# A change to a kernel

A Trainium2 kernel in Tile. Each change is traced through the code before it is run; then its result is given, and at the end why.

## The inputs

From the reference program:

~~~python
D_MODEL = 1024
BATCH = 1
SEQ = 512
DEPTH = 1
CHUNK = 64
MAX_STREAM_CHUNKS = 64
POOL_WINDOWS = (2, 4, 8, 16)
POOL_GROUPS = len(POOL_WINDOWS)
D_POOL = D_MODEL // 2
POOL_GW = D_POOL // POOL_GROUPS
D_CONV = D_MODEL // 2
CONV_WIDTH = 31
N_HEADS = 8
QK_NOPE = 64
QK_ROPE = 32
V_HEAD = 64
Q_LORA = 384
KV_LORA = 256
ROPE_THETA = 10000.0
Q_BLOCK = 128
N_BRANCH = 3
OFF_CONV = D_POOL
OFF_Q = OFF_CONV + 2 * D_CONV
OFF_KV = OFF_Q + Q_LORA
OFF_KR = OFF_KV + KV_LORA
OFF_GATE = OFF_KR + QK_ROPE
D_IN = OFF_GATE + N_BRANCH * D_MODEL
IN_SPLITS = (OFF_CONV, OFF_Q, OFF_KV, OFF_KR, OFF_GATE)
N_EXPERTS = 16
N_GROUPS = 4
EXPERTS_PER_GROUP = N_EXPERTS // N_GROUPS
TOPK_GROUPS = 1
TOP_K = 2
D_EXPERT = 512
MOE_BLOCK = 128
D_PLE = 256
DEEPNORM_ALPHA = (2 * DEPTH) ** 0.25
DEEPNORM_BETA = (8 * DEPTH) ** -0.25
LN_EPS = 1e-5
RMS_EPS = 1e-6
kernel_name = 'hybrid_pool_conv_mla_moe_deepnorm'
~~~

The reference program's inputs, by name, type and shape:

~~~text
x: float32 [1, 512, 1024]
p: float32 [1, 1, 512, 256]
positions: int32 [1, 512]
ln_in_g: float32 [1024]
ln_in_b: float32 [1024]
w_in: float32 [1, 1024, 5280]
b_gate: float32 [1, 3, 1024]
pool_w: float32 [1, 4, 128, 128]
pool_scale: float32 [1, 512]
pool_proj: float32 [1, 512, 1024]
conv_dw: float32 [1, 31, 512]
conv_b: float32 [1, 512]
conv_ln_g: float32 [1, 512]
conv_ln_b: float32 [1, 512]
conv_proj: float32 [1, 512, 1024]
q_norm_g: float32 [1, 384]
w_uq: float32 [1, 384, 768]
kv_norm_g: float32 [1, 256]
w_ukv: float32 [1, 256, 1024]
mla_proj: float32 [1, 512, 1024]
w_out: float32 [1, 1024, 1024]
ln1_g: float32 [1, 1024]
ln1_b: float32 [1, 1024]
w_router: float32 [1024, 16]
router_bias: float32 [16]
exp_w_up: float32 [1, 16, 1024, 1024]
exp_w_down: float32 [1, 16, 512, 1024]
ple_proj: float32 [1, 256, 1024]
ple_gate: float32 [1, 1024, 1024]
ln2_g: float32 [1, 1024]
ln2_b: float32 [1, 1024]
~~~

## The kernel

This version passes the check below. Parts that the changes do not touch are left out, as marked.

~~~python
import itertools
import math
from collections import deque
from contextlib import ExitStack
import concourse.bass as bass
import concourse.tile as tile
from concourse import mybir
from concourse._compat import with_exitstack
from concourse.masks import make_identity
F32 = mybir.dt.float32
F32R = mybir.dt.float32r
BF = mybir.dt.bfloat16
I32 = mybir.dt.int32
AF = mybir.ActivationFunctionType
OP = mybir.AluOpType
AX = mybir.AxisListType
PSUM = bass.MemoryType.PSUM
DRAM = bass.MemoryType.DRAM
P = 128
T = 512
D = 1024
KD = D // P
NT = T // P
NH = 8
E = 16
F = 512
CW = 31
ALPHA = 2.0 ** 0.25
LN_EPS = 1e-5
RMS_EPS = 1e-6
OFF_CONV = 512
OFF_Q = 1536
OFF_GATE = 2208
D_IN = 5280
PLO = (0, 240, 512)
HALF = 512
NEG = -1e30
NU = 13
NV = 10
NR = 8
NS = 7
# ... lines 42 to 44 left out
LA = 3
TAP_LAG = 3
GB_AT = 11
COUNT_AT = 9
FINAL = ('dp', 'dp', 'dp', 'dd')
def sl(i, n=P):
    return slice(i * n, (i + 1) * n)
@with_exitstack
def trunk_kernel(ctx: ExitStack, tc: tile.TileContext, a, out, dbg=None):
    nc = tc.nc
    dbg = dbg or {}
    def pool(stack, name, side="left", **kw):
        return stack.enter_context(tc.tile_pool(name=name, bufs=1, side=side, reuse_waits="tile", **kw))
    const = pool(ctx, "const")
    small = pool(ctx, "small")
    ring = pool(ctx, "ring")
# ... lines 61 to 63 left out
    pers = pool(ctx, "pers")
    gen = pool(mix, "gen")
    right = pool(mrg, "right", side="right")
    h_d = dram.tile([T, D], F32, name="h_d")
    h1_d = dram.tile([T, D], F32, name="h1_d")
    mg_d = dram.tile([D, T], F32, name="mg_d")
    th_d = dram.tile([D, T], F32, name="th_d")
    acc_d = dram.tile([T + P, D], F32, name="acc_d")
    def unit(name, shape, dt=F32R):
        return gen.tile([P] + list(shape), dt, name=name, tag="u", bufs=NU)
    def punit(name, shape, dt=F32R):
        return pers.tile([P] + list(shape), dt, name=name, tag="v", bufs=NV)
    def runit(name, shape, dt=F32R):
        return right.tile([P] + list(shape), dt, name=name, tag="r", bufs=NR)
    def wide(name, n=T, dt=F32):
        return gen.tile([P, n], dt, name=name, tag="s", bufs=NS)
    def keep2k(name, n=T, dt=F32):
        return gen.tile([P, n], dt, name=name, tag="zc", bufs=6)
    def tiny(name, n, bufs=3, dt=F32):
        return small.tile([P, n], dt, name=name, bufs=bufs)
    def acc(name):
        return psum.tile([P, 512], F32, name=name, tag="acc", bufs=4)
    def trp(name, dt=F32):
        return psum.tile([P, 512], dt, name=name, tag="tr", bufs=2)
    def rows(v, i0, n):
        return bass.AP(tensor=v.tensor, offset=v.offset + i0 * P, ap=[[P, n], [1, P]])
    def bcast(v, off, n):
        return bass.AP(tensor=v.tensor, offset=v.offset + off, ap=[[0, P], [1, n]])
    def tok(v, tt, n, w):
        return bass.AP(tensor=v.tensor, offset=v.offset + tt * P * w, ap=[[w, P], [1, n]])
    def wsrc(v, off, ld, nk, ncol):
        return bass.AP(tensor=v.tensor, offset=v.offset + off, ap=[[ld, P], [P * ld, nk], [1, ncol]])
    last_dve = [None]
    def split(raw, hi, lo, scale=None):
        if scale is None:
            nc.scalar.activation(hi, raw, AF.Copy)
            last_dve[0] = nc.vector.tensor_tensor(out=lo, in0=raw, in1=hi.bitcast(F32), op=OP.subtract)
        else:
            nc.scalar.activation(hi, raw, AF.Copy, scale=scale)
            last_dve[0] = nc.vector.scalar_tensor_tensor(out=lo, in0=raw, scalar=scale, in1=hi.bitcast(F32),
                                           op0=OP.mult, op1=OP.subtract)
    def mm3(o, lhs, rhs, first, last):
        nc.tensor.matmul(o, lhs[0], rhs[0], start=first, stop=False)
        nc.tensor.matmul(o, lhs[0], rhs[1], start=False, stop=False)
        nc.tensor.matmul(o, lhs[1], rhs[0], start=False, stop=last)
    ALL = slice(None)
    def pair(hl, *idx):
        return hl[0][idx], hl[1][idx]
    chunks = []
    ready, hls = {}, {}
    def want(key, name, off, ld, nk, ncol, alloc=None, gains=None):
        chunks.append((key, name, off, ld, nk, ncol, alloc, gains))
# ... lines 116 to 118 left out
    def raw_tile(key, shape):
        return gen.tile([P] + shape, F32, name="raw", tag="raw", bufs=3)
    def next_hl(nk, ncol):
        return [ring.tile([P, nk, ncol], F32R, name=n, tag=n, bufs=3) for n in ("whi", "wlo")]
    def emit_raw(i=None, alloc=None):
        i = len(raws) if i is None else i
        key, name, off, ld, nk, ncol = chunks[i][:6]
        pad = E if key[:2] == ("pg", 0) else 0
        raw = (alloc or raw_tile)(i, [nk, pad + ncol])
        if pad:
            nc.sync.dma_start(raw[:, :, :E], wsrc(a["w_router"], key[2] * 4 * P * E, E, nk, E))
        nc.sync.dma_start(raw[:, :, pad:], wsrc(a[name], off, ld, nk, ncol))
        raws[i] = raw
# ... lines 132 to 153 left out
    def take(key, ahead=2):
        i = next(i for i, c in enumerate(chunks) if c[0] == key)
        while emitted[0] < min(i + 1 + ahead, half_chunks):
            emit_chunk()
        while len(raws) < min(i + 4, half_chunks):
            emit_raw()
        return ready.pop(key)
    def junk(n):
        return gen.tile([P, D], BF, name="jk", tag="fa", bufs=1)[:, :n]
# ... lines 163 to 176 left out
    def norm_apply(x, g, b, stats, step, parts=1):
        for i in range(parts):
            c = sl(i, D // parts)
            nc.vector.scalar_tensor_tensor(out=x[:, c], in0=x[:, c], scalar=stats[step], in1=(g, b)[step][:, c],
                                           op0=(OP.add, OP.mult)[step], op1=(OP.mult, OP.add)[step])
    def load_gb(g, b, alloc, queue=nc.sync):
        r = []
        for n, v in (("lng", g), ("lnb", b)):
            t = alloc(n, [D], F32)
            queue.dma_start(t, bcast(v, 0, D))
            r.append(t)
        return r
    def dump(name, tt, src):
        if name in dbg:
            nc.gpsimd.dma_start(dbg[name][sl(tt), :], src)
    xt = []
    def load_x(tt):
        x = punit("xt", [D], F32)
        nc.sync.dma_start(x, tok(a["x"], tt, D, D))
        xt.append(x)
# ... lines 197 to 206 left out
    ident = const.tile([P, P], F32, name="ident")
    make_identity(nc, ident)
    def spin(n):
        if n:
            o = acc("spin")
            for i in range(n):
                nc.tensor.matmul(o, zb[:, :P], zb, start=True, stop=True)
    W = [int(w) for w in '21,1'.split(',')]
    spin(W[0])
    mhalf = const.tile([P, 8], F32, name="mhalf")
    nc.vector.memset(mhalf, -0.5)
    warm = small.tile([P, 1], F32, name="warm", bufs=1)
# ... lines 219 to 229 left out
    def want_qkv(hf):
        want(("uq", hf, 0), "w_uq", 384 * hf, 768, 2, 384, gains=[("q_norm_g", 0), ("q_norm_g", 1)])
        want(("uq", hf, 1), "w_uq", 384 * hf + 2 * P * 768, 768, 1, 384, gains=[("q_norm_g", 2)])
        if hf == 0:
            want_early("q")
        else:
            want_early1("q")
        want(("ukv", hf), "w_ukv", 512 * hf, D, 2, 512, gains=[("kv_norm_g", 0), ("kv_norm_g", 1)])
    EARLY = ['p2', 'q']
    def want_gate(br, m):
        want(("gl", br, m), "w_in", OFF_GATE + br * D + P * m, D_IN, KD, P)
    EARLY1 = []
    def want_early1(ev):
        for i, e in enumerate(EARLY1):
            if e == ev:
                want_gate(1, i)
    def want_early(ev):
        for i, e in enumerate(EARLY):
            if e == ev:
                want_gate(0, i)
    def want_gates(br, proj):
        n = (len(EARLY), len(EARLY1), 0)[br]
        for m in range(KD):
            if m + n < KD:
                want_gate(br, m + n)
            if proj and m % 2 == 0:
                want(("pj", br, m // 2), proj, P * m, D, 4, 256)
# ... lines 257 to 274 left out
    PLK = (4, 3)
    def want_ple(q):
        n = PLO[q + 1] - PLO[q]
        nk = PLK[q]
        for j in range((KD + nk - 1) // nk):
            want(("pg", q, j), "ple_gate", PLO[q] + nk * j * P * D, D, min(nk, KD - nk * j), n)
        want(("pp", q), "ple_proj", PLO[q], D, 2, n)
    def want_expert(part, e):
        nk = KD if part == "xu" else 4
        for k in range(nk):
            want((part, e, k), {"xu": "exp_w_up", "xd": "exp_w_down"}[part], (e * nk + k) * P * D, D, 1, D)
    def want_down(e):
        want_expert("xd", e)
# ... lines 288 to 296 left out
    def late_tile(nk, ncol):
        return [pers.tile([P, nk, ncol], F32R, name=n, tag="v", bufs=NV) for n in ("lhi", "llo")]
    want(("lp",), "ple_proj", HALF, D, 2, HALF, alloc=late_tile)
    for q in range(4):
        want(("lg", q), "ple_gate", HALF + 2 * q * P * D, D, 2, HALF, alloc=late_tile)
    N_LAST = 6
    for ch in 'w23':
# ... lines 304 to 307 left out
    def new_T(name, alloc):
        return [[alloc(f"{name}{s}{q}", [2, T]) for q in range(KD // 2)] for s in range(2)]
    def kT_of(hl, k, cols):
        return hl[0][k // 2][:, k % 2, cols], hl[1][k // 2][:, k % 2, cols]
    def transpose_split(src, tt, hl, banks):
        for q in range(4):
            pp = banks[q]("tp")
            for k in range(2):
                nc.tensor.transpose(pp[:, sl(k)], src[:, sl(2 * q + k)], ident)
            split(pp[:, :256].rearrange("p (k c) -> p k c", k=2), hl[0][q][:, :, sl(tt)], hl[1][q][:, :, sl(tt)])
    def w_in_tile(o, w, cols=ALL):
        for k in range(KD):
            mm3(o[:, cols], pair(w, ALL, k, ALL), kT_of(hT, k, cols), k == 0, k == KD - 1)
    first = {}
    def spare(name):
        return psum.tile([P, 512], F32, name=name, tag="sc", bufs=2)
    PM = 1
# ... lines 325 to 338 left out
    FC = [int(c) for c in '113']
# ... lines 340 to 343 left out
        tt = int(w[1])
# ... lines 345 to 361 left out
    vr = gen.tile([64, P], F32, name="vr", tag="s", bufs=NS)
# ... lines 363 to 370 left out
    dwr = gen.tile([32, 512], F32, name="dwr", tag="s", bufs=NS)
    nc.sync.dma_start(dwr[:CW, :], bass.AP(tensor=a["conv_dw"].tensor, offset=a["conv_dw"].offset,
                                              ap=[[512, CW], [1, 512]]))
    pos_i = gen.tile([P, NT], I32, name="pos_i", bufs=1)
    nc.sync.dma_start(pos_i, bass.AP(tensor=a["positions"].tensor, offset=a["positions"].offset,
                                       ap=[[1, P], [P, NT]]))
    vec = gen.tile([P, nvec], F32, name="vec", bufs=1)
# ... lines 378 to 380 left out
    vhalf = gen.tile([P, nvec], F32, name="vhalf", bufs=1)
    nc.vector.tensor_scalar(vhalf, vec, 0.5, None, op0=OP.mult)
    dw = gen.tile([P, 4, 32], F32, name="dw", bufs=1)
# ... lines 384 to 388 left out
    def vcol(name, i, half=False):
        c = vo[name] + i
        return (vhalf if half else vec)[:, c:c + 1]
    def conv_tile(key):
        if key in first:
            return first[key][0]
        ps = acc("c1")
        w_in_tile(ps, take(key))
        return ps
# ... lines 398 to 411 left out
    TN = [[int(c) for c in w] for w in '3642 2400 35967845 54468546 11 01201300'.split()]
    tap_it = taps()
    plan = []
    CN = 2
    def tap(n):
        plan.append((last_dve[0], n))
        if len(plan) > 3:
            do_tap()
    def do_tap():
        d, n = plan.pop(0)
        with tc.issue_after(d.ins):
            for _ in range(n):
                next(tap_it, None)
# ... lines 425 to 434 left out
        for tt in range(NT):
# ... lines 436 to 457 left out
    def zero_acc(zr):
        nc.gpsimd.memset(zr, 0.0)
        nc.gpsimd.dma_start(acc_d[sl(NT), :].rearrange("p (n c) -> p n c", n=2),
                            zr[:, None, :].to_broadcast([P, 2, 512]))
    zero_acc(wide("zr"))
    posf = gen.tile([P, NT], F32, name="posf", bufs=1)
    nc.vector.tensor_copy(posf, pos_i)
    invf = gen.tile([P, 16], F32, name="invf", bufs=1)
    for j in range(16):
        nc.gpsimd.memset(invf[:, j:j + 1], float(10000.0 ** (-j / 16.0)))
    angles = wide("angles").rearrange("p (s t i) -> p s t i", s=8, t=NT)
    ang = angles[:, 0]
    for tt in range(NT):
# ... lines 471 to 488 left out
    cos2 = gen.tile([P, NT, 2, 16], F32, name="cos2", bufs=1)
    sin2 = gen.tile([P, NT, 2, 16], F32, name="sin2", bufs=1)
# ... lines 491 to 494 left out
    def rope(o, x, tt, n):
        c = cos2[:, tt:tt + 1]
        s = sin2[:, tt:tt + 1]
        if n > 1:
            c = c.to_broadcast([P, n, 2, 16])
            s = s.to_broadcast([P, n, 2, 16])
        ta = gen.tile([P, n, 2, 16], F32, name="ropea", tag=f"ropea{n}", bufs=2)
        tb = gen.tile([P, n, 2, 16], F32, name="ropeb", tag=f"ropeb{n}", bufs=2)
        nc.vector.tensor_tensor(out=ta, in0=x, in1=c, op=OP.mult)
        nc.vector.tensor_tensor(out=tb, in0=x, in1=s, op=OP.mult)
        nc.vector.tensor_tensor(out=o[:, :, 0, :], in0=ta[:, :, 0, :], in1=tb[:, :, 1, :], op=OP.add)
        nc.vector.tensor_tensor(out=o[:, :, 1, :], in0=ta[:, :, 1, :], in1=tb[:, :, 0, :], op=OP.add)
    rcnt = gen.tile([P, 16], F32, name="rcnt", bufs=1)
# ... lines 508 to 513 left out
    krot = gen.tile([P, NT, 1, 2, 16], F32, name="krot", bufs=1)
# ... lines 515 to 535 left out
    def latents_T(tt, latq, latk):
        for k in range(5):
            pp = trp("tl")
            src = latq[:, sl(k)] if k < 3 else latk[:, sl(k - 3)]
            nc.tensor.transpose(pp[:, :P], src, ident)
            split(pp[:, :P], cT[k][:, 0, sl(tt)], cT[k][:, 1, sl(tt)])
    lat = latents(0)
    for tt in range(NT):
# ... lines 544 to 547 left out
    def gate(br, m):
        ps = acc("gl")
        w_in_tile(ps, take(("gl", br, m)))
        th = wide("th")
        nc.scalar.activation(th, ps, AF.Tanh, scale=0.5, bias=vcol("b_gate", br * KD + m, True))
        return th
    ths = {}
    def gate1(m):
        nc.gpsimd.dma_start(th_d[sl(m), :], gate(1, m))
    def early1(ev):
        for j, e in enumerate(EARLY1):
            if e == ev:
                gate1(j)
    def early(ev):
        for j, e in enumerate(EARLY):
            if e == ev:
                ths[j] = gate(0, j)
# ... lines 565 to 586 left out
    def pool_map(g):
        ps = acc("pg")
        mm3(ps, pair(pw, ALL, g, ALL), (mh[0][g // 2][:, g % 2, :], mh[1][g // 2][:, g % 2, :]), True, True)
        split(ps, pm[0][g // 2][:, g % 2, :], pm[1][g // 2][:, g % 2, :], vcol("pool_scale", g))
    QA = 1
    KVS = [int(c) for c in '']
    KR = 0
    PG = 2
# ... lines 595 to 602 left out
    def k_rope():
        pp = trp("tkr")
        for tt in range(NT):
            nc.tensor.transpose(pp[:32, sl(tt)], krot[:, tt].rearrange("p n s i -> p (n s i)"), ident)
        for j in range(2):
            split(pp[:32, None, :].to_broadcast([32, 2, T]), kT[j][0][64:96], kT[j][1][64:96])
# ... lines 609 to 612 left out
        def to_T(src, dst, tt):
            for j in range(2):
                pp = trp("tqk")
                for h in range(2):
                    nc.tensor.transpose(pp[:96, sl(h)], src[:, 2 * j + h, :], ident)
                split(pp[:96, :256].rearrange("p (h c) -> p h c", h=2), dst[j][0][:96, :, sl(tt)],
                      dst[j][1][:96, :, sl(tt)])
# ... lines 620 to 634 left out
        def k_heads(j):
            pk = acc("uk")
            for k in range(2):
                mm3(pk, pair(wkv, ALL, k, sl(j)), (cT[3 + k][:, 0, :], cT[3 + k][:, 1, :]), k == 0, k == 1)
            for h in range(2):
                split(pk[64 * h:64 * h + 64, :], kT[j][0][:64, h, :], kT[j][1][:64, h, :])
        def v_heads(tt):
            pv = acc("uv")[:, :256]
            for k in range(2):
                mm3(pv, (cT[3 + k][:, 0, sl(tt)], cT[3 + k][:, 1, sl(tt)]), pair(wkv, ALL, k, sl(1, 256)), k == 0, k == 1)
            for j in range(2):
                split(pv[:, sl(j)].rearrange("p (h c) -> p h c", h=2), v[j][:, tt, :, 0, :], v[j][:, tt, :, 1, :])
        for tt in range(NT):
# ... lines 648 to 662 left out
    def attend(t, h, qp):
# ... lines 664 to 668 left out
        if j == 0 and qp == 0:
            fas[h // 2] = gen.tile([P, T], F32, name="fa", tag="fa", bufs=1)
        fa = fas[h // 2]
        nk = 2 * qp + 2
        ph = [[gen.tile([P, 2, 256], F32R, name=f"pT{s}", tag="pt", bufs=5) for s in range(2)] for _ in range(qp + 1)]
        for s in range(2):
            nc.gpsimd.memset(ph[qp][s][:, 1, 0:P].bitcast(F32), 0.0)
        for qb in (2 * qp, 2 * qp + 1):
            n = P * (qb + 1)
            nn = max(n, 256)
            ps = psum.tile([P, 512], F32, name="sc", tag="sc", bufs=2)
# ... lines 680 to 697 left out
        po = psum.tile([P, 512], F32, name="po", tag="sc", bufs=2)
# ... lines 699 to 712 left out
    def project(br, m, src, th, part):
        if m % 2 == 0:
            wp[br] = take(("pj", br, m // 2))
        py = acc("y")
        for k in range(4):
            mm3(py, pair(wp[br], ALL, k, sl(m % 2)), (src(0, k), src(1, k)), k == 0, k == 3)
        nc.vector.scalar_tensor_tensor(out=th, in0=th, scalar=1.0, in1=py, op0=OP.add, op1=OP.mult)
        if part:
            pt_ = wide("part")
            nc.gpsimd.dma_start(pt_, mg_d[sl(m), :])
            nc.vector.tensor_tensor(out=th, in0=th, in1=pt_, op=OP.add)
# ... lines 724 to 774 left out
    def lunit(name, shape, dt=F32R):
        return moe.tile([P] + list(shape), dt, name=name, bufs=1)
    def wide(name, n=T, dt=F32):
        return moe.tile([P, n], dt, name=name, tag="s", bufs=4)
    def junk(n):
        return moe.tile([P, D], BF, name="jk", tag="s", bufs=4)[:, :n]
    def rt(n, *s, dt=F32):
        return moe.tile([P] + list(s), dt, name=n, bufs=1)
    raw_slots = deque([[pers, "v", NV, -1] for _ in range(NV)] + [[moe, "mr2", NR2, -1] for _ in range(NR2)])
    hl_slots = deque([(ring, ("whi", "wlo"), 3)] * 3 + [(moe, ("xhi", "xlo"), NP2)] * NP2)
    held = {"gb": True, "pg": True}
    late_raws = {next(i for i, c in enumerate(chunks) if c[0] == ("xu", 0, q)): t
                 for q, t in enumerate(("xe0", "xe1", "ae", "yb"))}
    def raw_free():
        i = raw_slots[0][3]
        return not held[i] if i in held else i < emitted[0]
    def raw_tile(owner, shape, dt=F32):
        slot = raw_slots[0]
        raw_slots.rotate(-1)
        slot[3] = owner
        return slot[0].tile([P] + shape, dt, name="raw", tag=slot[1], bufs=slot[2])
    def next_hl(nk, ncol):
        pl, tags, n = hl_slots[0]
        hl_slots.rotate(-1)
        return [pl.tile([P, nk, ncol], F32R, name=t, tag=t, bufs=n) for t in tags]
    def prefetch():
        while raw_free():
            i = next((i for i in range(emitted[0], len(chunks)) if i not in raws and i not in late_raws), None)
            if i is None:
                return
            if i == len(chunks) - N_LAST:
                for slot in [s_ for s_ in raw_slots if s_[1] == "v"]:
                    raw_slots.remove(slot)
                if not raw_free():
                    return
            emit_raw(i)
    def take(key, ahead=0):
        i = next(i for i, c in enumerate(chunks) if c[0] == key)
        advance(min(i + 1 + ahead, len(chunks)) - emitted[0])
        return ready.pop(key)
    def advance(n):
        for _ in range(n):
            emit_chunk()
            prefetch()
    def gather(si, xg):
        nc.gpsimd.indirect_dma_start(out=xg, out_offset=None, in_=h1_d[:, :],
                                     in_offset=bass.IndirectOffsetOnAxis(ap=si, axis=0),
                                     bounds_check=T - 1, oob_is_err=False)
        return xg
    first = emitted[0]
    while len(raws) < first + GB_AT:
        emit_raw()
    h1 = []
    for tt in range(NT):
        h1.append(resid.tile([P, D], F32, name=f"h1{tt}", bufs=1))
        nc.gpsimd.dma_start(h1[tt], h_d[sl(tt), :])
    gb1 = load_gb(a["ln1_g"], a["ln1_b"], lambda n, s_, dt: raw_tile("gb", s_))
    pg_hl = [raw_tile("pg", [4, PLO[1] + E], F32R) for _ in range(2)]
    pt = [wide(f"pt{j}").rearrange("p (t c) -> p t c", t=2) for j in range(2)]
    for j in range(2):
        nc.sync.dma_start(pt[j], bass.AP(tensor=a["p"].tensor, offset=a["p"].offset + j * 2 * P * 256,
                                         ap=[[256, P], [P * 256, 2], [1, 256]]))
    rbias = rt("rbias", E)
    nc.sync.dma_start(rbias, bcast(a["router_bias"], 0, E))
    prefetch()
    h1T = [lunit(f"h1T{s_}", [KD, T]) for s_ in range(2)]
    pT = [lunit(f"pT{s_}", [2, T]) for s_ in range(2)]
    desc = rt("desc", E)
    nc.gpsimd.iota(desc, pattern=[[-1, E]], base=E, channel_multiplier=0, allow_small_or_imprecise_dtypes=True)
    tri = rt("tri", P, dt=BF)
    nc.gpsimd.memset(tri, 1.0)
    nc.gpsimd.affine_select(out=tri, in_=tri, compare_op=OP.is_gt, fill=0.0, base=0, pattern=[[1, P]],
                            channel_multiplier=-1)
    ones = rt("ones", P, dt=BF)
    nc.gpsimd.memset(ones, 1.0)
    tokid = rt("tokid", NT)
    nc.gpsimd.iota(tokid, pattern=[[P, NT]], base=-T, channel_multiplier=1, allow_small_or_imprecise_dtypes=True)
    slotf = rt("slotf", P)
    nc.gpsimd.iota(slotf, pattern=[[1, P]], base=0, channel_multiplier=0, allow_small_or_imprecise_dtypes=True)
    trash = rt("trash", 1)
    nc.gpsimd.iota(trash, pattern=[[0, 1]], base=0, channel_multiplier=1, allow_small_or_imprecise_dtypes=True)
    ps = {}
    def w_out_tiles(n, q, tt, w):
        for k in range(2):
            mm3(ps[n, tt], kT_of(mT, 2 * q + k, sl(tt)), pair(w, ALL, k, ALL), q == 0 and k == 0, q == 3 and k == 1)
    s1 = rt("s1h", NT, 2)
    def w_out_done(n, tt):
        hr = h1[tt][:, sl(n, 512)]
        nc.vector.scalar_tensor_tensor(out=hr, in0=hr, scalar=ALPHA, in1=ps[n, tt], op0=OP.mult, op1=OP.add,
                                       accum_out=s1[:, tt, n:n + 1])
    for tt in range(NT):
        ps[0, tt] = acc("wo")
    for q in range(4):
        w = take(("wo", 0, q), LA)
        for tt in range(NT):
            w_out_tiles(0, q, tt, w)
        if q == 1:
            for k in range(2):
                pp = trp("pp")
                for tt in range(NT):
                    nc.tensor.transpose(pp[:, sl(tt)], pt[tt // 2][:, tt % 2, sl(k)], ident)
                nc.scalar.activation(pT[0][:, k, :], pp, AF.Copy, scale=0.5)
                nc.vector.scalar_tensor_tensor(out=pT[1][:, k, :], in0=pp, scalar=0.5, in1=pT[0][:, k, :].bitcast(F32),
                                               op0=OP.mult, op1=OP.subtract)
    for tt in range(NT):
        w_out_done(0, tt)
    w2 = [take(("wo", 1, q), 4 - q) for q in range(4)]
    aff = rt("aff", NT, E)
    def norm_sums(tt):
        w_out_done(1, tt)
        nm = tiny("nm", 1)
        nc.vector.tensor_scalar(nm, s1[:, tt, 0:1], s1[:, tt, 1:2], -1.0 / D, op0=OP.add, op1=OP.mult)
        return nm
    def norm_scale(tt, nm):
        s2 = tiny("s2", 1)
        nc.scalar.activation(junk(D), h1[tt], AF.Square, bias=nm, accum_out=s2)
        nc.vector.scalar_tensor_tensor(out=h1[tt], in0=h1[tt], scalar=nm, in1=gb1[0], op0=OP.add, op1=OP.mult)
        ve = tiny("ve", 1)
        nc.vector.tensor_scalar(ve, s2, 1.0 / D, LN_EPS, op0=OP.mult, op1=OP.add)
        rs = tiny("rs", 1)
        nc.gpsimd.tensor_tensor(out=rs, in0=ve, in1=mhalf[:, :1], op=OP.pow)
        return rs
    def norm_shift(tt, rs):
        nc.vector.scalar_tensor_tensor(out=h1[tt], in0=h1[tt], scalar=rs, in1=gb1[1], op0=OP.mult, op1=OP.add)
        nc.gpsimd.dma_start(h1_d[sl(tt), :], h1[tt])
        dump("h1", tt, h1[tt])
    def h1_T(tt, bank=trp):
        for q in range(2):
            pp = bank("tp")
            for k in range(4):
                nc.tensor.transpose(pp[:, sl(k)], h1[tt][:, sl(4 * q + k)], ident)
            split(pp.rearrange("p (k c) -> p k c", k=4), h1T[0][:, sl(q, 4), sl(tt)], h1T[1][:, sl(q, 4), sl(tt)])
    pw_ = {}
    pgs = {}
    def ple_gate(q, tt, k0=0, k1=KD):
        n = PLO[q + 1] - PLO[q] + (E if q == 0 else 0)
        if k0 == 0:
            pgs[q, tt] = acc("plg")[:, :n]
        for k in range(k0, k1):
            j, i = divmod(k, PLK[q])
            if ("pg", q, j) not in pw_:
                pw_["pg", q, j] = take(("pg", q, j))
            mm3(pgs[q, tt], (h1T[0][:, k, sl(tt)], h1T[1][:, k, sl(tt)]), pair(pw_["pg", q, j], ALL, i, ALL),
                k == 0, k == KD - 1)
    def ple_act(q, tt, th):
        pg = pgs[q, tt]
        if q == 0:
            nc.scalar.activation(aff[:, tt, :], pg[:, :E], AF.Tanh, scale=0.5)
            pg = pg[:, E:]
        nc.scalar.activation(th, pg, AF.Tanh, scale=0.5)
    def ple_proj(q, tt, pe):
        if ("pp", q) not in pw_:
            pw_["pp", q] = take(("pp", q))
        for k in range(2):
            mm3(pe, (pT[0][:, k, sl(tt)], pT[1][:, k, sl(tt)]), pair(pw_["pp", q], ALL, k, ALL), k == 0, k == 1)
    def ple_mm(q, tt, k0=0):
        ple_gate(q, tt, k0)
        n = PLO[q + 1] - PLO[q]
        th = moe.tile([P, n], F32, name="eth", bufs=3)
        ple_act(q, tt, th)
        pe = acc("pe") if q == 1 and tt < 2 else psum.tile([P, 512], F32, name="pe", tag="sc", bufs=2)
        ple_proj(q, tt, pe[:, :n])
        return q, tt, th, pe[:, :n]
    def ple_mul(th, pe):
        nc.vector.scalar_tensor_tensor(out=th, in0=th, scalar=1.0, in1=pe, op0=OP.add, op1=OP.mult)
    def ple_sum(q, tt, th):
        hr = h1[tt][:, PLO[q]:PLO[q + 1]]
        nc.vector.scalar_tensor_tensor(out=hr, in0=hr, scalar=ALPHA, in1=th, op0=OP.mult, op1=OP.add)
    def ple_add(q, tt, th, pe):
        ple_mul(th, pe)
        ple_sum(q, tt, th)
    def w_out_row(tt, qs):
        for q in qs:
            if q == 0:
                ps[1, tt] = psum.tile([P, 512], F32, name="wo", tag="sc", bufs=2)
            w_out_tiles(1, q, tt, w2[q])
    w_out_row(0, range(4))
    norm_shift(0, norm_scale(0, norm_sums(0)))
    w_out_row(1, range(4))
    sums = norm_sums(1)
    w_out_row(2, range(1))
    h1_T(0)
    norm_shift(1, norm_scale(1, sums))
    w_out_row(2, range(1, 4))
    w_out_row(3, range(1))
    sums = norm_sums(2)
    advance(1)
    h1_T(1)
    rs = norm_scale(2, sums)
    w_out_row(3, range(1, 4))
    sums = norm_sums(3)
    norm_shift(2, rs)
    rs = norm_scale(3, sums)
    mrg.close()
    moer = pool(ctx, "moer", side="right")
    raw_slots.extendleft([[moer, "mr3", NR3, -1] for _ in range(NR3)])
    for i, t in late_raws.items():
        emit_raw(i, lambda i, shape: moer.tile([P] + shape, F32, name="raw", tag=t, bufs=1))
    advance(1)
    norm_shift(3, rs)
    held["gb"] = False
    prefetch()
    th0 = [wide("th0").rearrange("p (t c) -> p t c", t=2)[:, :, :PLO[1]] for _ in range(2)]
    ple_gate(0, 0)
    ple_act(0, 0, th0[0][:, 0])
    h1_T(2, acc)
    ple_gate(0, 1, 0, 4)
    h1_T(3)
    ple_gate(0, 1, 4)
    ple_act(0, 1, th0[0][:, 1])
    advance(2)
    ple_gate(0, 2)
    ple_act(0, 2, th0[1][:, 0])
    ple_gate(0, 3)
    ple_act(0, 3, th0[1][:, 1])
    held["pg"] = False
    nc.vector.tensor_scalar(aff, aff, 1.0, 0.5, op0=OP.add, op1=OP.mult)
    sel = rt("sel", NT, E)
    nc.vector.tensor_tensor(out=sel, in0=aff, in1=rbias[:, None, :].to_broadcast([P, NT, E]), op=OP.add)
    s4 = sel.rearrange("p t (g e) -> p (t g) e", e=4)
    pr6 = rt("pr6", NT * 4, 6)
    nc.vector.tensor_tensor(out=pr6[:, :, 0:3], in0=s4[:, :, 0:3], in1=s4[:, :, 1:4], op=OP.add)
    nc.vector.tensor_tensor(out=pr6[:, :, 3:5], in0=s4[:, :, 0:2], in1=s4[:, :, 2:4], op=OP.add)
    nc.vector.tensor_tensor(out=pr6[:, :, 5:6], in0=s4[:, :, 0:1], in1=s4[:, :, 3:4], op=OP.add)
    gs = rt("gs", NT, 4)
    nc.vector.tensor_reduce(out=gs.rearrange("p t g -> p (t g)"), in_=pr6, axis=AX.X, op=OP.max)
    def first_max(v, n, name, o=None):
        mx = rt(name + "m", NT)
        nc.vector.tensor_reduce(out=mx, in_=v, axis=AX.X, op=OP.max)
        if o is None:
            o = rt(name, NT, n)
        nc.vector.tensor_tensor(out=o, in0=v, in1=mx[:, :, None].to_broadcast([P, NT, n]), op=OP.is_equal)
        nc.vector.tensor_tensor(out=o, in0=o, in1=desc[:, None, :n].to_broadcast([P, NT, n]), op=OP.mult)
        nc.vector.tensor_reduce(out=mx, in_=o, axis=AX.X, op=OP.max)
        nc.vector.tensor_tensor(out=o, in0=desc[:, None, :n].to_broadcast([P, NT, n]),
                                in1=mx[:, :, None].to_broadcast([P, NT, n]), op=OP.is_equal)
        return o
    kept = first_max(gs, 4, "keep")
    advance(1)
    pe0 = []
    for j in range(2):
        pe = psum.tile([P, 512], F32, name="pe0", tag="sc", bufs=2)
        pe0.append(pe.rearrange("p (t c) -> p t c", t=2)[:, :, :PLO[1]])
        for t2 in range(2):
            ple_proj(0, 2 * j + t2, pe0[j][:, t2])
    selm = rt("selm", NT, E)
    sm4 = selm.rearrange("p t (g e) -> p (t g) e", e=4)
    def per_expert(v):
        return v.rearrange("p t g -> p (t g)")[:, :, None].to_broadcast([P, NT * 4, 4])
    nc.vector.tensor_tensor(out=sm4, in0=s4, in1=per_expert(kept), op=OP.mult)
    off = rt("off", NT, 4)
    nc.vector.tensor_scalar(off, kept, 1.0, 1e30, op0=OP.subtract, op1=OP.mult)
    nc.vector.tensor_tensor(out=sm4, in0=sm4, in1=per_expert(off), op=OP.add)
    rv = [rt(f"rv{c}", NT, 3, E) for c in range(2)]
    oh = [rv[c][:, :, 2, :] for c in range(2)]
    first_max(selm, E, "oh0", oh[0])
    selm2 = rt("selm2", NT, E)
    nc.vector.scalar_tensor_tensor(out=selm2, in0=oh[0], scalar=-2e30, in1=selm, op0=OP.mult, op1=OP.add)
    first_max(selm2, E, "oh1", oh[1])
    ohb = rt("ohb", NT, E, dt=BF)
    nc.vector.tensor_tensor(out=ohb, in0=oh[0], in1=oh[1], op=OP.add)
    f0 = ple_mm(1, 0)
    ple_gate(1, 1)
    pps = trp("pos")
    for tt in range(NT):
        o = pps[:, sl(tt, E)]
        for t2 in range(tt + 1):
            nc.tensor.matmul(o, tri if t2 == tt else ones, ohb[:, t2, :], start=t2 == 0, stop=t2 == tt)
    wts = rt("wts", NT, 2)
    wsum = rt("wsum", NT)
    pk_ = rt("pk", NT, 2)
    prod = [rt(f"prod{c}", NT, E) for c in range(2)]
    for c in range(2):
        nc.vector.tensor_tensor(out=prod[c], in0=aff, in1=oh[c], op=OP.mult)
    for c in range(2):
        nc.vector.tensor_reduce(out=wts[:, :, c], in_=prod[c], axis=AX.X, op=OP.add)
    nc.vector.tensor_reduce(out=wsum, in_=wts, axis=AX.X, op=OP.add)
    for c in range(2):
        nc.vector.tensor_tensor(out=rv[c][:, :, 0, :], in0=oh[c], in1=tokid[:, :, None].to_broadcast([P, NT, E]),
                                op=OP.mult)
    nc.vector.reciprocal(wsum, wsum)
    pos = pps[:, :NT * E].rearrange("p (t e) -> p t e", t=NT)
    for c in range(2):
        nc.vector.tensor_tensor(out=prod[c], in0=pos, in1=oh[c], op=OP.mult)
    nc.vector.tensor_tensor(out=wts, in0=wts, in1=wsum[:, :, None].to_broadcast([P, NT, 2]), op=OP.mult)
    for c in range(2):
        nc.vector.tensor_reduce(out=pk_[:, :, c], in_=prod[c], axis=AX.X, op=OP.add)
    avs = []
    for c in range(2):
        nc.vector.tensor_tensor(out=rv[c][:, :, 1, :], in0=oh[c], in1=wts[:, :, c:c + 1].to_broadcast([P, NT, E]),
                                op=OP.mult)
        av = wide("av").rearrange("p (t s) -> p t s", t=NT)
        nc.vector.tensor_tensor(out=av, in0=slotf[:, None, :].to_broadcast([P, NT, P]),
                                in1=pk_[:, :, c:c + 1].to_broadcast([P, NT, P]), op=OP.is_equal)
        avs.append(av)
    for j in range(2):
        ple_mul(th0[j], pe0[j])
    f1 = ple_mm(1, 1, KD)
    ple_gate(1, 2, 0, 4)
    pslot = trp("slot")
    for c in range(2):
        for tt in range(NT):
            nc.tensor.matmul(pslot[:, :48], avs[c][:, tt, :], rv[c][:, tt].rearrange("p a e -> p (a e)"),
                             start=(c == 0 and tt == 0), stop=(c == 1 and tt == NT - 1))
    gidx = rt("gidx", E, dt=I32)
    nc.vector.tensor_scalar(gidx, pslot[:, :E], float(T), None, op0=OP.add)
    xg = moer.tile([P, D], F32, name="xg", tag="xg", bufs=1)
    nc.gpsimd.memset(xg, 0.0)
    gather(gidx[:, 0:1], xg)
    ple_add(*f0)
    f2 = ple_mm(1, 2, 4)
    ple_add(*f1)
    advance(1)
    for tt in range(NT):
        ple_sum(0, tt, th0[tt // 2][:, tt % 2])
    sv = rt("sv", 3, E)
    nc.vector.tensor_copy(sv.rearrange("p a e -> p (a e)"), pslot[:, :48])
    sif = rt("sif", E)
    nc.vector.tensor_scalar(sif, sv[:, 2, :], -1.0, 1.0, op0=OP.mult, op1=OP.add)
    nc.vector.scalar_tensor_tensor(out=sif, in0=sif, scalar=trash, in1=sv[:, 0, :], op0=OP.mult, op1=OP.add)
    sidx = rt("sidx", E, dt=I32)
    nc.vector.tensor_scalar(sidx, sif, float(T), None, op0=OP.add)
    ple_add(*f2)
    ple_gate(1, 3, 0, 4)
    advance(1)
    def gathered():
        return [moer.tile([P, KD, P], F32R, name=f"xe{s_}", tag=f"xe{s_}", bufs=1) for s_ in range(2)]
    def flip(xg, q, xe):
        pp = trp("tx")
        for k in range(4):
            nc.tensor.transpose(pp[:, sl(k)], xg[:, sl(4 * q + k)], ident)
        split(pp.rearrange("p (k c) -> p k c", k=4), xe[0][:, sl(q, 4), :], xe[1][:, sl(q, 4), :])
    def up_proj(xe, w_up, up, count):
        for _ in range(count):
            k, n, w = next(w_up)
            mm3(up[n], pair(xe, ALL, k, ALL), w, k == 0, k == KD - 1)
    def glu(up):
        s = wide("s")
        nc.scalar.activation(s, up[0], AF.Silu)
        nc.vector.tensor_tensor(out=s, in0=s, in1=up[1], op=OP.mult)
        return s
    def act_T(s, tag="ae"):
        pp = trp("ta")
        for k in range(4):
            nc.tensor.transpose(pp[:, sl(k)], s[:, sl(k)], ident)
        ae = moer.tile([P, 2, 4, P], F32R, name="ae", tag=tag, bufs=1)
        ae = [ae[:, s_] for s_ in range(2)]
        split(pp.rearrange("p (k c) -> p k c", k=4), ae[0], ae[1])
        return ae
    def down_proj(ae, w_dn):
        dn = [psum.tile([P, 512], F32, name="dn", tag="sc", bufs=2) for _ in range(2)]
        for k, n, w in w_dn:
            mm3(dn[n], pair(ae, ALL, k, ALL), w, k == 0, k == 3)
        return dn
    def scatter(dn, wt, si, tag="yb"):
        yb = moer.tile([P, D], F32, name="yb", tag=tag, bufs=1)
        for n in range(2):
            nc.scalar.activation(yb[:, sl(n, 512)], dn[n], AF.Copy, scale=wt)
        nc.gpsimd.indirect_dma_start(out=acc_d[:, :], out_offset=bass.IndirectOffsetOnAxis(ap=si, axis=0),
                                     in_=yb, in_offset=None, compute_op=OP.add)
    def stream(key, first, last, ahead=None):
        for k in range(first, last):
            w = take(key + (k,), ahead)
            for n in range(2):
                yield k, n, pair(w, ALL, 0, sl(n, 512))
    def row_stream(v, base, nk):
        for k in range(nk):
            raw = raw_tile(None, [2, 512])
            ix = small.tile([P, 1], I32, name="ix", bufs=4)
            nc.vector.tensor_scalar(ix, base, float(k * P), None, op0=OP.add)
            nc.gpsimd.indirect_dma_start(out=raw.rearrange("p n c -> p (n c)"), out_offset=None,
                                         in_=v.rearrange("l e k n -> (l e k) n"),
                                         in_offset=bass.IndirectOffsetOnAxis(ap=ix, axis=0))
            hl = next_hl(2, 512)
            split(raw, hl[0], hl[1])
            for n in range(2):
                yield k, n, pair(hl, ALL, n, ALL)
    def extra_block(i, cum, cume, eid, lane):
        def st(n, *s, dt=F32):
            return moe.tile([P] + list(s), dt, name=n, tag="x" + n, bufs=1)
        es = st("es", E)
        nc.vector.tensor_scalar(es, cum, float(i), None, op0=OP.is_le)
        le = st("le", E)
        nc.vector.tensor_scalar(le, cume, float(i), None, op0=OP.is_gt)
        nc.vector.tensor_tensor(out=es, in0=es, in1=le, op=OP.mult)
        eb = st("eb", 2, E)
        nc.vector.tensor_tensor(out=eb[:, 0, :], in0=es, in1=eid, op=OP.mult)
        nc.vector.tensor_scalar(eb[:, 1, :], cum, -1.0, float(i + 1), op0=OP.mult, op1=OP.add)
        nc.vector.tensor_tensor(out=eb[:, 1, :], in0=eb[:, 1, :], in1=es, op=OP.mult)
        er = st("er", 2)
        nc.vector.tensor_reduce(out=er, in_=eb, axis=AX.X, op=OP.add)
        shift = st("shift", 1)
        nc.vector.tensor_scalar(shift, er[:, 1:2], float(P), None, op0=OP.mult)
        pslot = trp("slot")
        for c in range(2):
            for tt in range(NT):
                hit = st("hit", E)
                nc.vector.tensor_tensor(out=hit, in0=oh[c][:, tt, :], in1=es, op=OP.mult)
                rv = st("rvx", 3)
                nc.vector.tensor_reduce(out=rv[:, 2:3], in_=hit, axis=AX.X, op=OP.add)
                nc.vector.tensor_tensor(out=rv[:, 0:1], in0=rv[:, 2:3], in1=tokid[:, tt:tt + 1], op=OP.mult)
                nc.vector.tensor_tensor(out=rv[:, 1:2], in0=rv[:, 2:3], in1=wts[:, tt, c:c + 1], op=OP.mult)
                sp = st("sp", 1)
                nc.vector.tensor_tensor(out=sp, in0=pk_[:, tt, c:c + 1], in1=shift, op=OP.subtract)
                av = wide("av")[:, :P]
                nc.vector.tensor_scalar(av, slotf, sp, None, op0=OP.is_equal)
                nc.tensor.matmul(pslot[:, :3], av, rv, start=(c == 0 and tt == 0), stop=(c == 1 and tt == NT - 1))
        sx = st("sx", 3)
        nc.vector.tensor_copy(sx, pslot[:, :3])
        sf = st("sf", 1)
        nc.vector.tensor_scalar(sf, sx[:, 2:3], -1.0, 1.0, op0=OP.mult, op1=OP.add)
        nc.vector.scalar_tensor_tensor(out=sf, in0=sf, scalar=trash, in1=sx[:, 0:1], op0=OP.mult, op1=OP.add)
        si = st("si", 1, dt=I32)
        nc.vector.tensor_scalar(si, sf, float(T), None, op0=OP.add)
        bu = st("bu", 1)
        nc.vector.tensor_scalar(bu, er[:, 0:1], float(D), lane, op0=OP.mult, op1=OP.add)
        bd = st("bd", 1)
        nc.vector.tensor_scalar(bd, er[:, 0:1], float(F), lane, op0=OP.mult, op1=OP.add)
        up = down_tiles()
        xg = raw_tile(None, [D])
        nc.gpsimd.memset(xg, 0.0)
        gather(si, xg)
        xe = gathered()
        for q in range(2):
            flip(xg, q, xe)
        up_proj(xe, row_stream(a["exp_w_up"], bu, KD), up, 2 * KD)
        scatter(down_proj(act_T(glu(up)), row_stream(a["exp_w_down"], bd, 4)), sx[:, 1:2], si, "xe0")
    def overflow(n_extra):
        with tc.If(n_extra > 0, label="extra"):
            eid = rt("eid", E)
            nc.gpsimd.iota(eid, pattern=[[1, E]], base=0, channel_multiplier=0, allow_small_or_imprecise_dtypes=True)
            lane = rt("lane", 1)
            nc.gpsimd.iota(lane, pattern=[[0, 1]], base=0, channel_multiplier=1, allow_small_or_imprecise_dtypes=True)
            cume = rt("cume", E)
            nc.vector.tensor_copy(cume[:, 0:1], over[:, 0:1])
            for j in range(1, E):
                nc.vector.tensor_tensor(out=cume[:, j:j + 1], in0=cume[:, j - 1:j], in1=over[:, j:j + 1], op=OP.add)
            cum = rt("cum", E)
            nc.vector.tensor_tensor(out=cum, in0=cume, in1=over, op=OP.subtract)
            for i in range(7):
                extra_block(i, cum, cume, eid, lane)
    def final_loads():
        for tt in range(NT):
            nc.sync.dma_start(h1[tt], acc_d[sl(tt), :])
    def up_part(e, half):
        if half == 0:
            ups[e] = [acc("up") for _ in range(2)]
        for q in range(2):
            k = 4 * half + 2 * q
            up_proj(xe, stream(("xu", e), k, k + 2, LA if e < E - 1 else 2), ups[e], 4)
            if half == 1 and e == 0:
                flip(xg, q, xe)
    def down_tiles(last=False):
        if last:
            return [acc("dn") for _ in range(2)]
        return [psum.tile([P, 512], F32, name="dn", tag="sc", bufs=2) for _ in range(2)]
    def down_part(dn, ae, e, k0, ahead):
        for k, n, w in stream(("xd", e), k0, k0 + 1, ahead):
            mm3(dn[n], pair(ae, ALL, k, ALL), w, k == 0, k == 3)
    def down(ae, e, tag="yb"):
        dn = down_tiles(e == E - 1)
        for k in range(4):
            down_part(dn, ae, e, k, LA)
        scatter(dn, sv[:, 1, e:e + 1], sidx[:, e:e + 1], tag)
    gb2 = []
    def last_downs(ae, s):
        dn = down_tiles()
        for k in range(4):
            down_part(dn, ae, E - 2, k, LA)
            if k == 1:
                ae2 = act_T(s, "xg")
        scatter(dn, sv[:, 1, E - 2:E - 1], sidx[:, E - 2:E - 1])
        assert len(raws) == len(chunks)
        down(ae2, E - 1, "xe0")
        advance(len(chunks) - emitted[0])
        tags = iter(("yb", "xg"))
        gb2.extend(load_gb(a["ln2_g"], a["ln2_b"],
                           lambda n, s_, dt: moer.tile([P] + s_, dt, name="lng2", tag=next(tags), bufs=1)))
    ups = {}
    xe = gathered()
    for q in range(2):
        flip(xg, q, xe)
    gather(gidx[:, 1:2], xg)
    ple_add(*ple_mm(1, 3, 4))
    up_part(0, 0)
    pcn = trp("cnt")
    for tt in range(NT):
        nc.tensor.matmul(pcn[:, :E], ones, ohb[:, tt, :], start=tt == 0, stop=tt == NT - 1)
    over = rt("over", E)
    nc.vector.tensor_scalar(over, pcn[:, :E], 128.0, None, op0=OP.is_gt)
    for j in (2, 3):
        nc.vector.scalar_tensor_tensor(out=over, in0=pcn[:, :E], scalar=128.0 * j, in1=over, op0=OP.is_gt, op1=OP.add)
    nov = rt("nov", 2)
    nc.vector.tensor_reduce(out=nov[:, 0:1], in_=over, axis=AX.X, op=OP.add)
    nc.vector.tensor_scalar(nov[:, 1:2], nov[:, 0:1], 1.0, None, op0=OP.min)
    novi = rt("novi", 2, dt=I32)
    nc.vector.tensor_copy(novi, nov)
    up_part(0, 1)
    for e in range(E):
        s = glu(ups[e])
        if 0 < e < E - 1:
            for q in range(2):
                flip(xg, q, xe)
        if e + 2 < E:
            gather(gidx[:, e + 2:e + 3], xg)
        if e == 0:
            for tt in range(NT):
                nc.gpsimd.tensor_scalar(h1[tt][:, HALF:], h1[tt][:, HALF:], ALPHA, None, op0=OP.mult)
                nc.gpsimd.dma_start(acc_d[sl(tt), :], h1[tt])
        if 0 < e < E - 1:
            down(ae, e - 1)
        elif e == E - 1:
            last_downs(ae, s)
        if 0 < e < E - 1:
            ae = act_T(s)
        if e + 1 < E:
            up_part(e + 1, 0)
            if e == 0:
                ae = act_T(s)
            up_part(e + 1, 1)
        if e == COUNT_AT:
            n_extra = nc.values_load(novi[0:1, 0:1], min_val=0, max_val=7)
            any_extra = nc.values_load(novi[0:1, 1:2], min_val=0, max_val=1)
            tc.mark_branch_hint_location("extra", any_extra, engines=mybir.ALL_ENGINES)
    manual.close()
    overflow(n_extra)
    manual.enter_context(tc.manual_schedule())
    final_loads()
    lg = [ready.pop(("lg", q)) for q in range(4)]
    lp = ready.pop(("lp",))
    eps = rt("eps", 1)
    nc.vector.memset(eps, LN_EPS)
    def columns(tt):
        n = 2 if tt == NT - 1 else 1
        return [slice(i * HALF // n, (i + 1) * HALF // n) for i in range(n)]
    def late_embedding(tt):
        pe, pg = acc("pe"), acc("plg")
        for k in range(2):
            mm3(pe, (pT[0][:, k, sl(tt)], pT[1][:, k, sl(tt)]), pair(lp, ALL, k, ALL), k == 0, k == 1)
        for c in columns(tt):
            for k in range(KD):
                mm3(pg[:, c], (h1T[0][:, k, sl(tt)], h1T[1][:, k, sl(tt)]), pair(lg[k // 2], ALL, k % 2, c),
                    k == 0, k == KD - 1)
        return pe, pg
    def gated(tt, pe, pg):
        th = wide("th")
        for c in columns(tt):
            nc.scalar.activation(th[:, c], pg[:, c], AF.Tanh, scale=0.5)
        if tt < NT - 1:
            ple_mul(th, pe)
        else:
            nc.scalar.activation(tiny("rs", 1), eps, AF.Sqrt)
        return th
    def final_norm(tt, th, pe):
        x = [h1[tt][:, sl(n, HALF)] for n in range(2)]
        cs_ = columns(tt)
        bst = tiny("bst", 24).rearrange("p (n c) -> p n c", c=6)[:, :2 * len(cs_)]
        if tt == NT - 1:
            for i, c in enumerate(cs_):
                nc.vector.bn_stats(out=bst[:, i, :], in_=x[0][:, c])
        for i, c in enumerate(cs_):
            if tt == NT - 1:
                ple_mul(th[:, c], pe[:, c])
            else:
                nc.vector.bn_stats(out=bst[:, i, :], in_=x[0][:, c])
            nc.vector.tensor_tensor(out=x[1][:, c], in0=x[1][:, c], in1=th[:, c], op=OP.add)
            nc.vector.bn_stats(out=bst[:, len(cs_) + i, :], in_=x[1][:, c])
        ag = tiny("ag", 2)
        nc.vector.bn_aggr(out=ag, in_=bst.rearrange("p n c -> p (n c)"))
        ve = tiny("ve", 1)
        rs = tiny("rs", 1)
        def scaled(n):
            nc.vector.scalar_tensor_tensor(out=x[n], in0=x[n], scalar=ag[:, 0:1], in1=gb2[0][:, sl(n, HALF)],
                                           op0=OP.subtract, op1=OP.mult)
        if tt < NT - 1:
            nc.vector.tensor_scalar(ve, ag[:, 1:2], LN_EPS, None, op0=OP.add)
            nc.gpsimd.tensor_tensor(out=rs, in0=ve, in1=mhalf[:, :1], op=OP.pow)
            scaled(1)
        else:
            nc.scalar.activation(rs, ag[:, 1:2], AF.Sqrt, bias=eps)
            nc.vector.tensor_scalar(ve, ag[:, 1:2], LN_EPS, -0.5, op0=OP.add, op1=OP.mult)
            scaled(1)
            nc.vector.reciprocal(rs, rs)
            nc.vector.scalar_tensor_tensor(out=ve, in0=rs, scalar=rs, in1=ve, op0=OP.mult, op1=OP.mult)
            r0, rs = rs, tiny("rs", 1)
            nc.vector.scalar_tensor_tensor(out=rs, in0=ve, scalar=1.5, in1=r0, op0=OP.add, op1=OP.mult)
        scaled(0)
        for n in (1, 0):
            if FINAL[tt][n] == "p":
                nc.scalar.activation(x[n], x[n], AF.Copy, scale=rs)
                nc.gpsimd.tensor_tensor(out=x[n], in0=x[n], in1=gb2[1][:, sl(n, HALF)], op=OP.add)
            else:
                nc.vector.scalar_tensor_tensor(out=x[n], in0=x[n], scalar=rs, in1=gb2[1][:, sl(n, HALF)],
                                               op0=OP.mult, op1=OP.add)
            nc.sync.dma_start(out[sl(tt), sl(n, HALF)], x[n])
    ths = {}
    for tt in range(NT):
        pe, pg = late_embedding(tt)
        ths[tt] = gated(tt, pe, pg)
        for t_ in {0: (), 1: (0, 1)}.get(tt, (tt,)):
            final_norm(t_, ths[t_], pe)
    manual.close()
_INS = ['x', 'p', 'positions', 'ln_in_g', 'ln_in_b', 'w_in', 'b_gate', 'pool_w', 'pool_scale', 'pool_proj',
        'conv_dw', 'conv_b', 'conv_ln_g', 'conv_ln_b', 'conv_proj', 'q_norm_g', 'w_uq', 'kv_norm_g', 'w_ukv',
        'mla_proj', 'w_out', 'ln1_g', 'ln1_b', 'w_router', 'router_bias', 'exp_w_up', 'exp_w_down', 'ple_proj',
        'ple_gate', 'ln2_g', 'ln2_b']
def kernel(**inputs):
    import numpy as np
    import concourse.bacc as bacc
    from concourse.bass_utils import run_bass_kernel_spmd
    nc = bacc.Bacc("TRN2", target_bir_lowering=False, num_devices=1)
    arrays, aps = {}, {}
    for name in _INS:
        v = np.ascontiguousarray(inputs[name])
        arrays[f"in_{name}_dram"] = v
        aps[name] = nc.dram_tensor(f"in_{name}_dram", v.shape, mybir.dt.from_np(v.dtype), kind="ExternalInput").ap()
    out = nc.dram_tensor("out_0_dram", (1, T, D), F32, kind="ExternalOutput").ap()
    with tile.TileContext(nc) as tc:
        trunk_kernel(tc, aps, out.rearrange("b t d -> (b t) d"))
    r = run_bass_kernel_spmd(nc, [arrays], core_ids=[0])
    return r.results[0]["out_0_dram"]
~~~

## The check

Each version is built for the chip and then run in the instruction-level simulator with its race detector on. The run must end, and the outputs must be finite and agree with the reference within bounds. A version can fail by a data race, a semaphore race, a deadlock, NaN or inf, wrong values, a read of memory that it has not written, or a refusal by the build. The simulator fills memory that was never written with NaN and refuses most reads of bytes that still belong to an earlier tile. Tile gives a tile its slot at its first write; tiles of one tag take their slots in the order in which the code first writes them, while other ready work may be reordered; a deadlock over slots is found when the kernel is built.

## Change 1, to the kernel above

~~~diff
--- before.py
+++ after.py
@@ -982,7 +982,7 @@
     h1_T(3)
     ple_gate(0, 1, 4)
     ple_act(0, 1, th0[0][:, 1])
-    advance(2)
+    advance(3)
     ple_gate(0, 2)
     ple_act(0, 2, th0[1][:, 0])
     ple_gate(0, 3)
@@ -1033,13 +1033,16 @@
     first_max(selm2, E, "oh1", oh[1])
     ohb = rt("ohb", NT, E, dt=BF)
     nc.vector.tensor_tensor(out=ohb, in0=oh[0], in1=oh[1], op=OP.add)
-    f0 = ple_mm(1, 0)
+    ple_gate(1, 0)
     ple_gate(1, 1)
     pps = trp("pos")
     for tt in range(NT):
         o = pps[:, sl(tt, E)]
         for t2 in range(tt + 1):
             nc.tensor.matmul(o, tri if t2 == tt else ones, ohb[:, t2, :], start=t2 == 0, stop=t2 == tt)
+    f0 = ple_mm(1, 0, KD)
+    ple_gate(1, 2, 0, 4)
+    f1 = ple_mm(1, 1, KD)
     wts = rt("wts", NT, 2)
     wsum = rt("wsum", NT)
     pk_ = rt("pk", NT, 2)
@@ -1067,10 +1070,6 @@
         nc.vector.tensor_tensor(out=av, in0=slotf[:, None, :].to_broadcast([P, NT, P]),
                                 in1=pk_[:, :, c:c + 1].to_broadcast([P, NT, P]), op=OP.is_equal)
         avs.append(av)
-    for j in range(2):
-        ple_mul(th0[j], pe0[j])
-    f1 = ple_mm(1, 1, KD)
-    ple_gate(1, 2, 0, 4)
     pslot = trp("slot")
     for c in range(2):
         for tt in range(NT):
@@ -1078,24 +1077,20 @@
                              start=(c == 0 and tt == 0), stop=(c == 1 and tt == NT - 1))
     gidx = rt("gidx", E, dt=I32)
     nc.vector.tensor_scalar(gidx, pslot[:, :E], float(T), None, op0=OP.add)
+    sv = rt("sv", 3, E)
+    nc.vector.tensor_copy(sv.rearrange("p a e -> p (a e)"), pslot[:, :48])
     xg = moer.tile([P, D], F32, name="xg", tag="xg", bufs=1)
     nc.gpsimd.memset(xg, 0.0)
     gather(gidx[:, 0:1], xg)
+    for j in range(2):
+        ple_mul(th0[j], pe0[j])
     ple_add(*f0)
     f2 = ple_mm(1, 2, 4)
     ple_add(*f1)
+    ple_gate(1, 3, 0, 4)
     advance(1)
-    for tt in range(NT):
-        ple_sum(0, tt, th0[tt // 2][:, tt % 2])
-    sv = rt("sv", 3, E)
-    nc.vector.tensor_copy(sv.rearrange("p a e -> p (a e)"), pslot[:, :48])
-    sif = rt("sif", E)
-    nc.vector.tensor_scalar(sif, sv[:, 2, :], -1.0, 1.0, op0=OP.mult, op1=OP.add)
-    nc.vector.scalar_tensor_tensor(out=sif, in0=sif, scalar=trash, in1=sv[:, 0, :], op0=OP.mult, op1=OP.add)
-    sidx = rt("sidx", E, dt=I32)
-    nc.vector.tensor_scalar(sidx, sif, float(T), None, op0=OP.add)
+    f3 = ple_mm(1, 3, 4)
     ple_add(*f2)
-    ple_gate(1, 3, 0, 4)
     advance(1)
     def gathered():
         return [moer.tile([P, KD, P], F32R, name=f"xe{s_}", tag=f"xe{s_}", bufs=1) for s_ in range(2)]
@@ -1255,7 +1250,14 @@
     for q in range(2):
         flip(xg, q, xe)
     gather(gidx[:, 1:2], xg)
-    ple_add(*ple_mm(1, 3, 4))
+    ple_add(*f3)
+    for tt in range(NT):
+        ple_sum(0, tt, th0[tt // 2][:, tt % 2])
+    sif = rt("sif", E)
+    nc.vector.tensor_scalar(sif, sv[:, 2, :], -1.0, 1.0, op0=OP.mult, op1=OP.add)
+    nc.vector.scalar_tensor_tensor(out=sif, in0=sif, scalar=trash, in1=sv[:, 0, :], op0=OP.mult, op1=OP.add)
+    sidx = rt("sidx", E, dt=I32)
+    nc.vector.tensor_scalar(sidx, sif, float(T), None, op0=OP.add)
     up_part(0, 0)
     pcn = trp("cnt")
     for tt in range(NT):
~~~

### Trace

1. The hunks in order.
   - `advance(2)` becomes `advance(3)`: weight chunks, raw slots and hl slots.
   - `f0 = ple_mm(1, 0)` splits into `ple_gate(1, 0)` and, after the `pos` matmuls, `ple_mm(1, 0, KD)`. `ple_gate(1, 2, 0, 4)` and `f1` follow it: tags `acc`, `eth`.
   - `ple_mul(th0[j], pe0[j])` moves behind `gather`: tag `sc`.
   - `sv` moves up next to `gidx`: PSUM `slot`.
   - `ple_gate(1, 3, 0, 4)` moves up and `f3` is formed early: `acc`, `eth`, `sc`.
   - `ple_add(*f3)`, the `ple_sum(0, ...)` loop, `sif` and `sidx` go after the flips and the second gather: `h1`, tag `s`.

2. Does `ple_mm(1, 0, KD)` lose its gate? `if k0 == 0` is false, so `pgs[1, 0]` stays. `range(KD, KD)` is empty. The earlier `ple_gate(1, 0)` ran k 0..7 with start at 0 and stop at 7. `ple_gate(1, 2, 0, 4)` runs k 0..3, and `ple_mm(1, 2, 4)` adds 4..7 in the same bank. Row 3 does the same. The groups are complete.

3. `acc` has 4 slots. In first-write order: pgs00, tp, tp, pgs01 | pgs02, pgs03, pgs10, pgs11 | pe10, pgs12, pe11, pgs13 | up, up. Taken as a cycle, pe10 needs `ple_act(0, 2)` and pgs12 needs `ple_act(0, 3)`, both old. pe11 needs `ple_act(1, 0)`, issued inside f0 before it. pgs13 needs `ple_act(1, 1)`, issued inside f1. The two `up` banks need the multiply in `ple_add(*f0)` and `ple_act(1, 2)`. Each of these releases is written before the matmul that needs it.

4. `sc` has 2 slots, pe0[0] and pe0[1], then pe12 and pe13. pe0 is now held until after `gather`. Can PE block on pe12 while DVE waits for PE? The moved multiplies follow `gidx`, which needs `pslot`, and the `pslot` matmuls precede pe12 on PE. The `avs` behind `pslot` need `pps`, which is older still. There is no cycle. pe13 needs the second multiply, also earlier. The first `dn` pair comes after `ple_add(*f3)`.

5. `eth` has 3 slots: f0, f1, f2, then f3 takes f0's. The last reader of f0's tile is `ple_sum` in `ple_add(*f0)`, written before f3. The ACT write of f3 waits on a DVE instruction that needs only pe10 and its own th, so it closes.

6. Tag `s` has 4 slots: th0[0], th0[1], av, av. The next user is `s = wide("s")` in `glu(ups[0])`, after `up_part(0, 1)`. The delayed `ple_sum(0, ...)` stands before `up_part(0, 0)`, so th0 is released in time.

7. Chunks. The `wo` takes end one chunk ahead, and two `advance(1)` bring the count past `wo` to 3. The `want_ple` order gives pg00, pg01, pp0, pg10, pg11, pg12, pp1, if the omitted call sites are plain. Old: 5, 6, then `take(("pp", 1))` makes 7, then 8 and 9. New: 6, 7, the take adds none, then 8 and 9. The totals before the flips agree.

8. Could the earlier pg12 conversion wait on a tile whose readers come later? Those readers are `ple_gate(0, 2)`, `ple_gate(0, 3)` or the q = 0 projections. Their banks wait only on earlier ACT and DVE work, so PE reaches them alone. pp1, converted after `kept`, could displace pg10 only if there were very few hl slots. The old code had chunk 8's conversion written before row 3's gate, which reads pg10, and it passed. Chunk 8 now comes after `ple_gate(1, 3, 0, 4)`, which is looser. The body of emit_chunk and NP2 are left out.

9. Late raws: `xe0` and `xe1` hold raws of xu 0 and 1. The first `flip` into `xe` needs chunks 8 and 9 converted, and both `advance(1)` calls remain before `gathered()`. Raw rotation still stops at `held["pg"]`, so its slots keep their order.

10. `pslot` has two DVE readers, `gidx` and `sv`, both after the last slot matmul and before the `tx` transposes. `sv` is complete before `sif` reads it. `sidx` is first read in `down(ae, 0)` at e = 1. `trash` is an early iota. Operands are unchanged: each DVE multiply takes one PSUM tensor, and GpSimd touches none.

11. `h1`: columns 0:240 are now updated after 240:512, which is disjoint. The DMA to `acc_d` at e == 0 comes later. `h1T` was written before. The sums are the same.

12. PSUM starts: pe11 and the half-finished pgs12 are in separate tiles, so separate banks. The Trainium skill's PSUM page says a starting matmul clears bits over its own bank and quadrants only, so the open group survives.

13. No fault was found. The riskiest new access is f3's write into f0's `eth` slot and pe0's `sc` bank. It is closed by `ple_mul(th0[j], pe0[j])` and `ple_add(*f0)` standing before it. The remainder of doubt is hl depth in unseen lines. The forecast is a pass.

Verdict before the run: it passes the check (chance of passing: 88 in 100).

### Result

The version passed the check. It also gave the right result on a Trainium2 chip.

## Why change 1 passed

A near version deadlocked:

~~~text
DeadlockException: Deadlock detected!
Tile raw_5223 (needed by I-5224, InstDMACopy from kernel.py::130) is waiting for a slot of tag 'v' of pool 'pers' (bufs=10); all of that tag's slots are held by raw_4378, raw_4408, raw_4452, raw_4482, raw_4516, raw_4520, raw_4652, raw_4913, raw_4915, raw_4917.
Tile xe1_5170 (needed by I-5177, InstTensorTensor from kernel.py::100) is waiting for a slot of tag 'xe1' (without tag= or offset=, a tile's tag is its name) of pool 'moer' (bufs=1); all of that tag's slots are held by raw_4713.
[cut]
~~~

From that version to this one:

~~~diff
--- before.py
+++ after.py
@@ -1092,4 +1092,5 @@
     f3 = ple_mm(1, 3, 4)
     ple_add(*f2)
+    advance(1)
     def gathered():
         return [moer.tile([P, KD, P], F32R, name=f"xe{s_}", tag=f"xe{s_}", bufs=1) for s_ in range(2)]
@@ -1250,5 +1251,4 @@
         flip(xg, q, xe)
     gather(gidx[:, 1:2], xg)
-    advance(1)
     ple_add(*f3)
     for tt in range(NT):
~~~

The easiest place to break is the late raw slots. `late_raws` puts the raw of `("xu", 0, 1)` in tag `xe1` of `moer` with `bufs=1`, and `gathered()` later takes the same slot for the gathered rows. `flip` first writes it through `split`, so that raw must already have been converted.

The count closes this. The `wo` takes end one chunk ahead, two `advance(1)` give 3, `advance(3)` gives 6, and the one after `kept` gives 7. The last two give 8 and 9. Chunk 8 is `("xu", 0, 0)` and chunk 9 is `("xu", 0, 1)`. The `advance(1)` just before `def gathered()` therefore emits the reader that frees `xe1`.

The near version put that call after both flips and the second gather, so only 8 chunks were converted beforehand. Its message shows this: `xe1_5170` waits while `raw_4713` holds the slot, with no complaint about `xe0` in the printed part. The release stood behind the write that needed it. The full `v` tag behind `raw_5223` is likely a consequence; the message is cut and emit_chunk is left out.

The deciding rule comes from the code's `bufs=1` and `tc.manual_schedule()` and from the message: with one slot and a fixed engine order, the slot's last reader must not be queued behind the new tile's first write on the same engine.

The trace in hindsight. The forecast was right. Step 9 decided it, using step 7's count: "both `advance(1)` calls remain before `gathered()`". The count recomputes to 9 before the flips.

Step 5 is false where it says the DVE instruction "needs only pe10 and its own th": `ple_sum` also reads `hr`, a slice of `h1[tt]`, and stands on DVE behind the moved `ple_mul(th0[j], pe0[j])`. The order still closes.

Step 8 rested on the left-out emit_chunk and `NP2`; the pass settles that the hl depth suffices for this order. Step 13 named the `eth` and `sc` reuse as riskiest, while the near run broke at `xe1`. Step 7's assumption about `want_ple` call sites fits the message.

To carry over. When prefetch calls are moved around a tile that reuses a single-slot tag, count the chunks converted before that tile's first write and check that the old occupant's last reader is among them.
